# Removing the debug modes from the trunk and folding the program builder into the entry point

A Trainium2 kernel in raw Bass, reviewed for correctness before it was run.

## The reference

~~~python
import jax, jax.numpy as jnp
from jax import lax
import numpy as np
D_MODEL = 1024
BATCH = 1
SEQ = 512
DEPTH = 2
D_MIX = D_MODEL
POOL_WINDOWS = (2, 4, 8, 16)
POOL_GROUPS = len(POOL_WINDOWS)
POOL_WIDTH = D_MIX // 4
POOL_CH = POOL_WIDTH // POOL_GROUPS
SG_HEADS = 4
SG_WIDTH = D_MIX // 4
SG_DIM = SG_WIDTH // SG_HEADS
SG_CHUNK = 128
MLA_HEADS = 8
MLA_WIDTH = D_MIX - POOL_WIDTH - SG_WIDTH
V_DIM = MLA_WIDTH // MLA_HEADS
QK_NOPE = 64
QK_ROPE = 32
Q_LORA = D_MODEL // 4
KV_LORA = D_MODEL // 8
ROPE_THETA = 10000.0
Q_BLOCK = 128
ATTN_SCALE = (QK_NOPE + QK_ROPE) ** -0.5
IN_SPLITS = (POOL_WIDTH,
             POOL_WIDTH + SG_WIDTH,
             POOL_WIDTH + 2 * SG_WIDTH,
             POOL_WIDTH + 2 * SG_WIDTH + Q_LORA,
             POOL_WIDTH + 2 * SG_WIDTH + Q_LORA + KV_LORA)
N_IN = POOL_WIDTH + 2 * SG_WIDTH + Q_LORA + KV_LORA + QK_ROPE
N_EXPERTS = 64
TOP_K = 8
N_EXPERT_GROUPS = 8
TOPK_GROUPS = 4
EXPERT_FF = D_MODEL // 4
SHARED_FF = EXPERT_FF
ROUTED_SCALE = 2.5
EXPERT_BLOCK = 128
EPS = 1e-6
MAX_POS_OFFSET = 1024
kernel_name = 'hymba_pool_sgu_mla_moe_adaln'
def _rms_norm(x, gain=None):
    xf = x.astype(jnp.float32)
    y = xf * lax.rsqrt(jnp.mean(xf * xf, axis=-1, keepdims=True) + EPS)
    if gain is not None:
        y = y * gain.astype(jnp.float32)
    return y.astype(x.dtype)
def _ada_norm(x, shift, scale):
    return _rms_norm(x) * (1 + scale) + shift
def _pool_mixer(a, w_pool, pool_scale):
    b, s, _ = a.shape
    af = a.astype(jnp.float32)
    csum = jnp.cumsum(af, axis=1)
    t = jnp.arange(1, s + 1, dtype=jnp.float32)[:, None]
    means = []
    for g, w in enumerate(POOL_WINDOWS):
        cg = csum[..., g * POOL_CH:(g + 1) * POOL_CH]
        lag = jnp.pad(cg, ((0, 0), (w, 0), (0, 0)))[:, :s]
        means.append((cg - lag) / jnp.minimum(t, float(w)))
    d = (jnp.stack(means, axis=2) - af.reshape(b, s, POOL_GROUPS, POOL_CH)).astype(a.dtype)
    y = jnp.einsum('bsgc,gcd->bsgd', d, w_pool).reshape(b, s, POOL_WIDTH)
    return y * pool_scale
def _spatial_gating(u, v, w_spatial, b_spatial):
    b, s, _ = u.shape
    u = jax.nn.gelu(u)
    vf = jax.nn.gelu(v).astype(jnp.float32)
    mu = jnp.mean(vf, axis=-1, keepdims=True)
    var = jnp.mean(jnp.square(vf - mu), axis=-1, keepdims=True)
    vn = ((vf - mu) * lax.rsqrt(var + EPS)).astype(v.dtype)
    vn = vn.reshape(b, s // SG_CHUNK, SG_CHUNK, SG_HEADS, SG_DIM)
    causal = jnp.tril(jnp.ones((SG_CHUNK, SG_CHUNK), w_spatial.dtype))
    mixed = jnp.einsum('htk,bnkhd->bnthd', w_spatial * causal, vn) + b_spatial.T[:, :, None]
    return u * mixed.reshape(b, s, SG_WIDTH)
def _rope(x, cos, sin):
    half = x.shape[-1] // 2
    xf = x.astype(jnp.float32)
    x1, x2 = xf[..., :half], xf[..., half:]
    return jnp.concatenate([x1 * cos - x2 * sin, x2 * cos + x1 * sin], axis=-1).astype(x.dtype)
def _latent_attention(cq, ckv, k_pe, positions, g_q, w_uq, g_kv, w_ukv):
    b, s, _ = cq.shape
    q = (_rms_norm(cq, g_q) @ w_uq).reshape(b, s, MLA_HEADS, QK_NOPE + QK_ROPE)
    kv = (_rms_norm(ckv, g_kv) @ w_ukv).reshape(b, s, MLA_HEADS, QK_NOPE + V_DIM)
    q_nope, q_pe = q[..., :QK_NOPE], q[..., QK_NOPE:]
    k_nope, v = kv[..., :QK_NOPE], kv[..., QK_NOPE:]
    inv_freq = ROPE_THETA ** (-jnp.arange(0, QK_ROPE, 2, dtype=jnp.float32) / QK_ROPE)
    ang = positions.astype(jnp.float32)[..., None] * inv_freq
    cos, sin = jnp.cos(ang), jnp.sin(ang)
    q_pe = _rope(q_pe, cos[:, :, None], sin[:, :, None])
    k_pe = _rope(k_pe, cos, sin)
    outs = []
    for i in range(s // Q_BLOCK):
        q0, k_end = i * Q_BLOCK, (i + 1) * Q_BLOCK
        scores = (jnp.einsum('bqhd,bkhd->bhqk', q_nope[:, q0:k_end], k_nope[:, :k_end])
                  + jnp.einsum('bqhr,bkr->bhqk', q_pe[:, q0:k_end], k_pe[:, :k_end])
                  ).astype(jnp.float32) * ATTN_SCALE
        causal = jnp.arange(k_end)[None, :] <= (q0 + jnp.arange(Q_BLOCK))[:, None]
        probs = jax.nn.softmax(jnp.where(causal, scores, -jnp.inf), axis=-1).astype(v.dtype)
        outs.append(jnp.einsum('bhqk,bkhd->bqhd', probs, v[:, :k_end]))
    return jnp.concatenate(outs, axis=1).reshape(b, s, MLA_WIDTH)
def _token_mixer(h, positions, w_in, w_pool, pool_scale, w_spatial, b_spatial,
                 g_q, w_uq, g_kv, w_ukv, w_out):
    a, u, v, cq, ckv, k_pe = jnp.split(h @ w_in, IN_SPLITS, axis=-1)
    y = jnp.concatenate([
        _pool_mixer(a, w_pool, pool_scale),
        _spatial_gating(u, v, w_spatial, b_spatial),
        _latent_attention(cq, ckv, k_pe, positions, g_q, w_uq, g_kv, w_ukv),
    ], axis=-1)
    return y @ w_out
def _swiglu(x, w_gate, w_up, w_down):
    return (jax.nn.silu(x @ w_gate) * (x @ w_up)) @ w_down
def _route(xf, w_router, router_bias):
    t = xf.shape[0]
    per_group = N_EXPERTS // N_EXPERT_GROUPS
    scores = jax.nn.sigmoid((xf @ w_router).astype(jnp.float32))
    sel = scores + router_bias.astype(jnp.float32)
    group_score = lax.top_k(sel.reshape(t, N_EXPERT_GROUPS, per_group), 2)[0].sum(-1)
    top_groups = lax.top_k(group_score, TOPK_GROUPS)[1]
    group_mask = jax.nn.one_hot(top_groups, N_EXPERT_GROUPS).sum(1) > 0
    sel = jnp.where(jnp.repeat(group_mask, per_group, axis=1), sel, -jnp.inf)
    top_idx = lax.top_k(sel, TOP_K)[1]
    top_w = jnp.take_along_axis(scores, top_idx, axis=-1)
    top_w = top_w / jnp.sum(top_w, axis=-1, keepdims=True) * ROUTED_SCALE
    return top_idx, top_w
def _routed_experts(xf, top_idx, top_w, w_gate, w_up, w_down):
    t, d = xf.shape
    n_assign = t * TOP_K
    flat_e = top_idx.reshape(-1)
    order = jnp.argsort(flat_e)
    e_sorted = flat_e[order]
    tok_sorted = (order // TOP_K).astype(jnp.int32)
    w_sorted = top_w.reshape(-1)[order].astype(xf.dtype)
    counts = jnp.bincount(flat_e, length=N_EXPERTS)
    padded = (counts + EXPERT_BLOCK - 1) // EXPERT_BLOCK * EXPERT_BLOCK
    pad_end = jnp.cumsum(padded)
    pad_start = pad_end - padded
    start = jnp.cumsum(counts) - counts
    dest = pad_start[e_sorted] + jnp.arange(n_assign) - start[e_sorted]
    n_blocks = -(-(n_assign + N_EXPERTS * (EXPERT_BLOCK - 1)) // EXPERT_BLOCK)
    n_rows = n_blocks * EXPERT_BLOCK
    row_tok = jnp.full((n_rows,), t, jnp.int32).at[dest].set(tok_sorted)
    row_w = jnp.zeros((n_rows,), xf.dtype).at[dest].set(w_sorted)
    block_e = jnp.minimum(
        jnp.searchsorted(pad_end, jnp.arange(n_blocks) * EXPERT_BLOCK, side='right'),
        N_EXPERTS - 1)
    x_rows = jnp.concatenate([xf, jnp.zeros((1, d), xf.dtype)], axis=0)[row_tok]
    x_rows = x_rows.reshape(n_blocks, EXPERT_BLOCK, d)
    def expert_block(args):
        xb, e = args
        return _swiglu(xb, w_gate[e], w_up[e], w_down[e])
    y_rows = lax.map(expert_block, (x_rows, block_e)).reshape(n_rows, d)
    return jax.ops.segment_sum(y_rows * row_w[:, None], row_tok, num_segments=t + 1)[:t]
def _moe(h, w_router, router_bias, w_gate, w_up, w_down, ws_gate, ws_up, ws_down):
    b, s, d = h.shape
    xf = h.reshape(b * s, d)
    top_idx, top_w = _route(xf, w_router, router_bias)
    y = _routed_experts(xf, top_idx, top_w, w_gate, w_up, w_down) + _swiglu(xf, ws_gate, ws_up, ws_down)
    return y.reshape(b, s, d)
def setup_inputs(seed: int = 0) -> dict:
    key = jax.random.key(seed)
    ks = jax.random.split(key, 26)
    L = DEPTH
    f32 = jnp.float32
    def nrm(k, shape, fan_in, mult=1.0):
        return jax.random.normal(k, shape, f32) * (mult * fan_in ** -0.5)
    def gain(k, shape):
        return 1.0 + 0.02 * jax.random.normal(k, shape, f32)
    offsets = jax.random.randint(ks[2], (BATCH, 1), 0, MAX_POS_OFFSET, dtype=jnp.int32)
    positions = offsets + jnp.arange(SEQ, dtype=jnp.int32)[None, :]
    return {
        'x': jax.random.normal(ks[0], (BATCH, SEQ, D_MODEL), f32),
        'c': jax.random.normal(ks[1], (BATCH, D_MODEL), f32),
        'positions': positions,
        'w_ada': nrm(ks[3], (L, D_MODEL, 6 * D_MODEL), D_MODEL, 0.5),
        'b_ada': 0.02 * jax.random.normal(ks[4], (L, 6 * D_MODEL), f32),
        'w_in': nrm(ks[5], (L, D_MODEL, N_IN), D_MODEL),
        'w_pool': nrm(ks[6], (L, POOL_GROUPS, POOL_CH, POOL_CH), POOL_CH),
        'pool_scale': gain(ks[7], (L, POOL_WIDTH)),
        'w_spatial': nrm(ks[8], (L, SG_HEADS, SG_CHUNK, SG_CHUNK), SG_CHUNK),
        'b_spatial': gain(ks[9], (L, SG_HEADS, SG_CHUNK)),
        'g_q': gain(ks[10], (L, Q_LORA)),
        'w_uq': nrm(ks[11], (L, Q_LORA, MLA_HEADS * (QK_NOPE + QK_ROPE)), Q_LORA),
        'g_kv': gain(ks[12], (L, KV_LORA)),
        'w_ukv': nrm(ks[13], (L, KV_LORA, MLA_HEADS * (QK_NOPE + V_DIM)), KV_LORA),
        'w_out': nrm(ks[14], (L, D_MIX, D_MODEL), D_MIX),
        'w_router': nrm(ks[15], (L, D_MODEL, N_EXPERTS), D_MODEL),
        'router_bias': 0.01 * jax.random.normal(ks[16], (L, N_EXPERTS), f32),
        'w_gate': nrm(ks[17], (L, N_EXPERTS, D_MODEL, EXPERT_FF), D_MODEL),
        'w_up': nrm(ks[18], (L, N_EXPERTS, D_MODEL, EXPERT_FF), D_MODEL),
        'w_down': nrm(ks[19], (L, N_EXPERTS, EXPERT_FF, D_MODEL), EXPERT_FF),
        'ws_gate': nrm(ks[20], (L, D_MODEL, SHARED_FF), D_MODEL),
        'ws_up': nrm(ks[21], (L, D_MODEL, SHARED_FF), D_MODEL),
        'ws_down': nrm(ks[22], (L, SHARED_FF, D_MODEL), SHARED_FF),
        'final_gain': gain(ks[23], (D_MODEL,)),
    }
def reference(x, c, positions, w_ada, b_ada, w_in, w_pool, pool_scale, w_spatial, b_spatial,
              g_q, w_uq, g_kv, w_ukv, w_out, w_router, router_bias, w_gate, w_up, w_down,
              ws_gate, ws_up, ws_down, final_gain):
    cond = jax.nn.silu(c)
    for l in range(DEPTH):
        mod = (cond @ w_ada[l] + b_ada[l])[:, None, :]
        shift1, scale1, gate1, shift2, scale2, gate2 = jnp.split(mod, 6, axis=-1)
        h = _ada_norm(x, shift1, scale1)
        x = x + gate1 * _token_mixer(h, positions, w_in[l], w_pool[l], pool_scale[l],
                                     w_spatial[l], b_spatial[l], g_q[l], w_uq[l],
                                     g_kv[l], w_ukv[l], w_out[l])
        h = _ada_norm(x, shift2, scale2)
        x = x + gate2 * _moe(h, w_router[l], router_bias[l], w_gate[l], w_up[l], w_down[l],
                             ws_gate[l], ws_up[l], ws_down[l])
    return _rms_norm(x, final_gain)
_drawn_inputs = setup_inputs
def setup_inputs(seed=0):
    import zlib
    import numpy as np
    out = dict(_drawn_inputs(seed))
    spreads = {}
    factors = {'b_spatial': 2.807, 'g_q': 7.034, 'g_kv': 3.618, 'final_gain': 2.908}
    for name, (base, spread) in spreads.items():
        noise = np.random.default_rng([zlib.crc32(name.encode()), seed]).standard_normal(out[name].shape)
        drawn = base * np.exp(spread * noise) if base else spread * noise
        out[name] = __import__('jax').numpy.asarray(drawn.astype(out[name].dtype))
    for name, factor in factors.items():
        out[name] = (out[name] * factor).astype(out[name].dtype)
    return out
~~~

## The kernel before

This version passed the check below.

Parts that the change does not touch are left out, as marked.

~~~python
from contextlib import ExitStack
import numpy as np
import concourse.bass as bass
from concourse import mybir
ALU = mybir.AluOpType
ACT = mybir.ActivationFunctionType
AX = mybir.AxisListType.X
F32 = mybir.dt.float32
F32R = mybir.dt.float32r
BF16 = mybir.dt.bfloat16
I32 = mybir.dt.int32
U32 = mybir.dt.uint32
P = 128
D = 1024
DC = D // P
T = 512
TJ = T // P
DEPTH = 2
WINDOWS = (2, 4, 8, 16)
GROUP = 64
HEADS, NOPE, ROPE, VDIM = 8, 64, 32, 64
QK = NOPE + ROPE
SCALE = QK ** -0.5
SGH = 4
NIN = 1184
COL_A, COL_U, COL_V, COL_CQ, COL_CKV, COL_PE = 0, 256, 512, 768, 1024, 1152
QL = 256
E, TOPK, NG, PER_G, TOPG = 64, 8, 8, 8, 4
FF = 256
EPS = 1e-6
MAX_BLOCKS = T * TOPK // P + E * (P - 1) // P
MAX_PAIRS = (MAX_BLOCKS + 1) // 2
MIN_PAIRS = T * TOPK // P // 2
LEAST = 4
NTAB = 2 * MAX_PAIRS + 2
NO_SLOT = 65536.0
MASKED = -1.0e30
TAKEN = -2.0e30
PI = float(np.pi)
CONST = {}
def lay_constants():
    parts, at = [], 0
    def put(name, a):
        nonlocal at
        a = np.asarray(a, np.float32).reshape(a.shape[0], -1)
        full = np.zeros((P, a.shape[1]), np.float32)
        full[: a.shape[0]] = a
        CONST[name] = (at, a.shape[1])
        parts.append(full)
        at += a.shape[1]
    k, t = np.arange(P)[:, None], np.arange(P)[None, :]
    put("ident", np.eye(P))
    put("ones", np.ones((P, P)))
    put("before", k < t)
    put("upto", k <= t)
    put("causal", np.where(t <= k, 0.0, MASKED))
    band = np.zeros((P, 4, 3, P))
    for g, w in enumerate(WINDOWS):
        inside = (k <= t) & (k > t - w)
        band[:, g, 0] = inside / np.minimum(t + 1, w) - (k == t)
        band[:, g, 1] = inside / w - (k == t)
        band[:, g, 2] = (k - P > t - w) / w
    put("band", band)
    put("slots", np.broadcast_to(t, (P, P)))
    put("lower_group", np.broadcast_to(np.arange(8)[None, :] < np.arange(8)[:, None], (P, 8, 8)))
    put("token", k + P * np.arange(TJ)[None, :] - NO_SLOT)
    put("block", np.broadcast_to(np.arange(NTAB), (P, NTAB)))
    put("even", np.broadcast_to(2 * np.arange(MAX_PAIRS + 1), (P, MAX_PAIRS + 1)))
    put("steps", np.broadcast_to(P * np.arange(TJ), (P, TJ)))
    freq = (10000.0 ** (-np.arange(0, ROPE, 2, dtype=np.float64) / ROPE)).astype(np.float32)
    put("freq", np.concatenate([np.zeros(NOPE), freq, freq, np.zeros(P - QK)])[:, None])
    put("eps", np.full((P, 1), EPS))
    put("zero", np.zeros((P, 1)))
    return np.concatenate(parts, axis=1)
lay_constants()
NCONST = sum(n for _, n in CONST.values())
def wait(eng, sem, value):
    if isinstance(value, int) and value <= 0:
        return
    eng.wait_ge(sem, value)
def later(s, n):
    return not isinstance(s.n, int) or s.n >= n
class Step:
    def __init__(self, half, par):
        self.half, self.par = half, par
        self.n = half * 2 + par
    def __add__(self, k):
        return Step(self.half + (self.par + k) // 2, (self.par + k) % 2)
def trunk(nc, ins, out, scratch, debug=None):
    x_in, c_in, positions = ins["x"], ins["c"], ins["positions"]
    h2_dram, y_dram = scratch
    stack = ExitStack()
    with stack:
        def sb_in(where, name, shape, dt=F32):
            return where.enter_context(nc.sbuf_tensor(name, shape, dt))
        def sb(name, shape, dt=F32):
            return sb_in(stack, name, shape, dt)
        def sem(name):
            return stack.enter_context(nc.semaphore(name))
        const = sb("const", [P, NCONST])
        def cst(name, rows=P):
            at, n = CONST[name]
            return const[0:rows, at:at + n]
        ident, ones = cst("ident"), cst("ones")
        x = sb("x", [P, TJ, D])
        mod = sb("mod", [P, 6, D])
        rotary = sb("rotary", [P, 2, T])
        cos, sin = rotary[:, 0, :], rotary[:, 1, :]
        h = sb("h", [P, 2, D])
        hT = sb("hT", [P, DC, T])
        mixT = sb("mixT", [P, DC, T])
        stat = sb("stat", [P, 32])
        identb = sb("identb", [P, P], BF16)
        causalb = sb("causalb", [P, P], BF16)
        SHIFT1, SCALE1, GATE1, SHIFT2, SCALE2, GATE2 = range(6)
        bank = [stack.enter_context(nc.psum_tensor(f"bank{i}", [P, 512], F32)) for i in range(8)]
        def dram(name, l):
            return ins[name][bass.ds(l, 1)]
        gathered_dma = [sem(f"gathered_dma{i}") for i in range(2)]
        scattered_dma = [sem(f"scattered_dma{i}") for i in range(2)]
        s_start = sem("s_start")
        s_final_load, s_final, s_out = sem("s_final_load"), sem("s_final"), sem("s_out")
        start_block = nc.Block()
        with start_block as block:
            @block.sync
            def _(sp):
                sp.dma_start(const[:], ins["const"]).then_inc(s_start, 16)
                sp.dma_start(x[:], x_in.rearrange("o (j p) n -> p (o j) n", p=P)).then_inc(s_start, 16)
                sp.dma_start(hT[:, 0, :].bitcast(I32), positions.to_broadcast([P, T])).then_inc(s_start, 16)
            @block.vector
            def _(dve):
                done = [48]
                def link(i):
                    done[0] += 1
                    i.then_inc(s_start, 1)
                    dve.wait_ge(s_start, done[0])
                dve.wait_ge(s_start, 48)
                link(dve.tensor_copy(identb[:], ident))
                link(dve.tensor_copy(causalb[:], cst("causal")))
                ang, turns, red = hT[:, 1, :], hT[:, 2, :], hT[:, 3, :]
                link(dve.tensor_copy(red, hT[:, 0, :].bitcast(I32)))
                link(dve.tensor_scalar(ang, red, cst("freq"), None, ALU.mult))
                MAGIC = 1.5 * 2.0 ** 23
                TURN1, TURN2 = 6.28125, float(np.float32(2 * np.pi - 6.28125))
                for shift, to in ((0.0, sin), (0.25, cos)):
                    link(dve.tensor_scalar(turns, ang, 1.0 / (2 * PI), shift, ALU.mult, ALU.add))
                    link(dve.tensor_scalar(turns, turns, MAGIC, None, ALU.add))
                    link(dve.tensor_scalar(turns, turns, -MAGIC, None, ALU.add))
                    link(dve.scalar_tensor_tensor(out=red, in0=turns, scalar=-TURN1, in1=ang, op0=ALU.mult, op1=ALU.add))
                    link(dve.scalar_tensor_tensor(out=red, in0=turns, scalar=-TURN2, in1=red, op0=ALU.mult, op1=ALU.add))
                    link(dve.tensor_scalar(red, red, shift * 2 * PI, None, ALU.add))
                    link(dve.tensor_scalar(to, red, PI, -PI, ALU.min, ALU.max))
            @block.scalar
            def _(act):
                act.wait_ge(s_start, 48 + 4 + 14)
                act.activation(sin, sin, ACT.Sin).then_inc(s_start, 1)
                act.activation(cos, cos, ACT.Sin).then_inc(s_start, 1)
                act.wait_ge(s_start, 48 + 4 + 16)
        cum_pairs = nc.gpsimd.alloc_register("cum_pairs")
        nc.gpsimd.reg_mov(cum_pairs, 0)
        layers = stack.enter_context(ExitStack())
        l = layers.enter_context(nc.Fori(0, DEPTH if debug is None else 1))
        mixer(nc, ins, l, locals())
        if debug != "mixer":
            experts(nc, ins, l, locals())
        layers.close()
        with nc.Block() as block:
            gain = mod[:, 0, :]
            @block.sync
            def _(sp):
                if debug is None:
                    sp.dma_start(gain, ins["final_gain"].rearrange("(o n) -> o n", o=1).to_broadcast([P, D])).then_inc(s_final_load, 16)
                else:
                    sp.dma_start(gain, x[:, 0, :]).then_inc(s_final_load, 16)
                for j in range(TJ):
                    sp.wait_ge(s_final, 11 + j)
                    sp.dma_start(out.rearrange("o (j p) n -> p (o j) n", p=P)[:, j, :], x[:, j, :]).then_inc(s_out, 16)
                sp.wait_ge(s_out, 16 * TJ)
            @block.scalar
            def _(act):
                for j in range(TJ):
                    act.activation(hT[:, 2 * j:2 * j + 2, :].rearrange("p a n -> p (a n)"), x[:, j, :], ACT.Square,
                                   accum_out=stat[:, j:j + 1]).then_inc(s_final, 1)
                act.wait_ge(s_final, TJ)
                act.activation(stat[:, 4:8], stat[:, 0:4], ACT.Sqrt, bias=cst("eps"), scale=1.0 / D).then_inc(s_final, 1)
            @block.vector
            def _(dve):
                dve.wait_ge(s_final, 5)
                dve.reciprocal(stat[:, 8:12], stat[:, 4:8]).then_inc(s_final, 5)
                dve.wait_ge(s_final, 10)
                dve.wait_ge(s_final_load, 16)
                for j in range(TJ):
                    if debug is None:
                        dve.scalar_tensor_tensor(out=x[:, j, :], in0=x[:, j, :], scalar=stat[:, 8 + j:9 + j], in1=gain,
                                                 op0=ALU.mult, op1=ALU.mult).then_inc(s_final, 1)
                    else:
                        dve.nop().then_inc(s_final, 1)
def clear(nc, sems):
    nums = [s.num for s in sems]
    assert max(nums) - min(nums) + 1 == len(nums)
    nc.all_engine_barrier(sems_to_clear=range(min(nums), max(nums) + 1))
def mixer(nc, ins, l, v):
    const, cst, x, mod, cos, sin, h, hT, mixT, stat, bank, dram = (
        v[k] for k in "const cst x mod cos sin h hT mixT stat bank dram".split())
    ident, ones, identb, causalb = v["ident"], v["ones"], v["identb"], v["causalb"]
    SHIFT1, SCALE1, GATE1 = 0, 1, 2
    with ExitStack() as stack:
        def sb(name, shape, dt=F32):
            return stack.enter_context(nc.sbuf_tensor(name, shape, dt))
        sems = []
        def sem(name):
            sems.append(stack.enter_context(nc.semaphore(name)))
            return sems[-1]
        w_in = sb("w_in_sb", [P, DC, NIN])
        w_out = w_in[:].rearrange("p a b -> p (a b)")[:, 0:DC * D].rearrange("p (m n) -> p m n", m=DC)
        w_uq = sb("w_uq_sb", [P, 2, HEADS, QK])
        w_uq_rot = sb("w_uq_rot", [P, 2, HEADS, QK])
        w_k_rot = sb("w_k_rot", [P, DC, QK])
        w_ukv = sb("w_ukv_sb", [P, HEADS, NOPE + VDIM])
        w_sp = sb("w_sp", [P, SGH, P])
        w_spT = sb("w_spT", [P, SGH, P])
        b_sp = sb("b_sp", [1, SGH, P])
        w_pool = sb("w_pool_sb", [P, 2, P])
        pool_scale = sb("pool_scale_sb", [P, 2])
        g_q, g_kv = sb("g_q_sb", [P, 2]), sb("g_kv_sb", [P, 1])
        cond = sb("cond", [P, 2, DC])
        a_sb, v_sb = sb("a_sb", [P, TJ, 256]), sb("v_sb", [P, TJ, 256])
        latent = sb("latent", [P, 3, T])
        q_sb, k_sb = sb("q_sb", [QK, 2, T]), sb("k_sb", [QK, 2, T])
        k_pe = mixT[:, 0:2, :]
        tmp = sb("tmp", [P, 2, T])
        b_row = v["rotary"][0:1, :, :]
        acc = sb("acc", [P, 2, 512])
        w_ada = sb("w_ada_sb", [P, 2, DC // 2, 512])
        rs = sb("rs", [P, 4 * HEADS * TJ])
        bn = sb("bn", [P, TJ, 8])
        v_att = hT[:, 0:4, :].rearrange("p j (h d) -> p j h d", h=HEADS)
        o_att = hT[:, 4:8, :]
        probs = h[:, :, 0:512]
        probsT = h[:, :, 512:1024]
        dT = tmp
        d_small, d_in, d_mid, d_out = sem("d_small"), sem("d_in"), sem("d_mid"), sem("d_out")
        d_ada = [sem("d_ada0"), sem("d_ada1")]
        d_row = [sem("d_row0"), sem("d_row1")]
        s_cond, s_ms, s_rms, s_link, s_alink = sem("s_cond"), sem("s_ms"), sem("s_rms"), sem("s_link"), sem("s_alink")
        s_unit, s_acc, s_modps, s_mod = sem("s_unit"), sem("s_acc"), sem("s_modps"), sem("s_mod")
        s_h, s_hTps, s_hT = sem("s_h"), sem("s_hTps"), sem("s_hT")
        s_rot, s_av, s_ave, s_vg = sem("s_rot"), sem("s_av"), sem("s_ave"), sem("s_vg")
        s_proj, s_pe, s_u, s_lat = sem("s_proj"), sem("s_pe"), sem("s_u"), sem("s_lat")
        s_sq, s_ssq, s_root, s_norm = sem("s_sq"), sem("s_ssq"), sem("s_root"), sem("s_norm")
        s_vn, s_wsT, s_wsTe, s_mixed, s_sg = sem("s_vn"), sem("s_wsT"), sem("s_wsTe"), sem("s_mixed"), sem("s_sg")
        s_dT, s_dTe, s_yT, s_yTe = sem("s_dT"), sem("s_dTe"), sem("s_yT"), sem("s_yTe")
# ... lines 253 to 257 left out
        N_SOFT = HEADS * TJ
        with nc.Block() as block:
            @block.sync
            def _(sp):
                def ada(u):
# ... lines 263 to 265 left out
                    if half == 0:
                        wait(sp, s_modps, q - 1)
                        sp.dma_start(b_row[:, q % 2, :], dram("b_ada", l)[:, q * 512:q * 512 + 512]).then_inc(d_row[q % 2], 16)
                sp.dma_start(cond[:, 0, :], ins["c"].rearrange("o (p c) -> p (o c)", c=DC)).then_inc(d_small, 16)
                ada(0)
                ada(1)
# ... lines 272 to 308 left out
            def _(act):
                act.wait_ge(d_small, 16)
                act.activation(cond[:, 1, :], cond[:, 0, :], ACT.Silu).then_inc(s_cond, 1)
                for j in range(TJ):
                    act.activation(mixT[:, 2 * j:2 * j + 2, :].rearrange("p a n -> p (a n)"), x[:, j, :], ACT.Square,
                                   accum_out=stat[:, j:j + 1]).then_inc(s_ms, 1)
                act.wait_ge(s_ms, TJ)
                act.activation(stat[:, 4:8], stat[:, 0:4], ACT.Sqrt, bias=cst("eps"), scale=1.0 / D).then_inc(s_rms, 1)
                def mod_out(q):
                    act.wait_ge(s_modps, q + 1)
                    bias = 1.0 if q // 2 in (SCALE1, 4) else 0.0
                    act.activation(mod[:, q // 2, (q % 2) * 512:(q % 2) * 512 + 512], bank[7][:], ACT.Copy, bias=bias).then_inc(s_mod, 1)
                for q in range(4):
# ... lines 322 to 334 left out
                for n in range(2):
                    act.wait_ge(s_ssq, n + 1)
                    act.activation(tmp[:, n, :], bank[4 + n][:], ACT.Sqrt, bias=cst("eps"), scale=1.0 / (QL if n == 0 else P)).then_inc(s_root, 1)
                for j in range(TJ):
                    act.wait_ge(s_vn, j + 1)
# ... lines 340 to 367 left out
            def _(dve):
# ... lines 369 to 373 left out
                def ada(q):
# ... lines 375 to 377 left out
                    for half in range(2):
                        u = 2 * q + half
                        dve.wait_ge(d_ada[u % 2], 16 * (u // 2 + 1))
                        for c in range(4):
                            w, s = w_ada[:, u % 2, c, :], cond[:, 1, 4 * half + c:4 * half + c + 1]
                            if half == 0 and c == 0:
                                i = dve.tensor_scalar(acc[:, q % 2, :], w, s, None, ALU.mult)
                            else:
                                i = dve.scalar_tensor_tensor(out=acc[:, q % 2, :], in0=w, scalar=s, in1=acc[:, q % 2, :], op0=ALU.mult, op1=ALU.add)
                            if c < 3:
                                link(i)
                            else:
                                i.then_inc(s_unit, 1)
                                dve.wait_ge(s_unit, u + 1)
# ... lines 392 to 405 left out
                dve.wait_ge(s_rms, 1)
                link(dve.reciprocal(stat[:, 8:12], stat[:, 4:8]))
                dve.wait_ge(s_mod, 4)
                for j in range(TJ):
                    wait(dve, s_hTps, j - 1)
                    link(dve.scalar_tensor_tensor(out=h[:, j % 2, :], in0=x[:, j, :], scalar=stat[:, 8 + j:9 + j], in1=mod[:, SCALE1, :], op0=ALU.mult, op1=ALU.mult))
                    dve.tensor_tensor(h[:, j % 2, :], h[:, j % 2, :], mod[:, SHIFT1, :], ALU.add).then_inc(s_h, 1)
                for j in range(TJ):
# ... lines 414 to 420 left out
                R = slice(NOPE, QK)
# ... lines 422 to 434 left out
                for m in range(3):
                    g = g_q[:, m:m + 1] if m < 2 else g_kv[:, 0:1]
                    i = dve.scalar_tensor_tensor(out=latent[:, m, :], in0=latent[:, m, :], scalar=g, in1=tmp[:, m // 2, :], op0=ALU.mult, op1=ALU.mult)
                i.then_inc(s_norm, 1)
# ... lines 439 to 443 left out
                dve.tensor_tensor(w_spT[:], bank[6][:].rearrange("p (h t) -> p h t", h=SGH),
                                  cst("upto").unsqueeze(1).to_broadcast([P, SGH, P]), ALU.mult).then_inc(s_wsTe, 1)
                for m in range(2):
                    dve.wait_ge(s_dT, m + 1)
# ... lines 448 to 476 left out
                for i in range(TJ):
                    dst = o_att[:, i, :].rearrange("p (h d) -> p h d", d=VDIM)
                    dve.tensor_tensor(dst, dst, sums[:, :, i].unsqueeze(2).to_broadcast([P, HEADS, VDIM]), ALU.mult).then_inc(s_o, 1)
                dve.wait_ge(s_mod, 6)
                for j in range(TJ):
# ... lines 482 to 487 left out
            def _(pe):
# ... lines 489 to 533 left out
                for m in range(2):
                    for gg in range(2):
                        g = 2 * m + gg
                        for j in range(TJ):
                            dst = bank[2 + m][64 * gg:64 * gg + 64, j * P:j * P + P]
                            kind = 0 if j == 0 else 1
                            i = pe.matmul(dst, a_sb[:, j, g * 64:g * 64 + 64], const[:, at + (g * 3 + kind) * P:at + (g * 3 + kind + 1) * P],
                                          start=True, stop=j == 0)
                            if j:
                                i = pe.matmul(dst, a_sb[:, j - 1, g * 64:g * 64 + 64], const[:, at + (g * 3 + 2) * P:at + (g * 3 + 3) * P],
                                              start=False, stop=True)
                    i.then_inc(s_dT, 1)
# ... lines 546 to 564 left out
                def project(hd):
                    if hd == 0:
# ... lines 567 to 569 left out
                        pe.wait_ge(s_vatte, TJ)
                    else:
                        pe.wait_ge(s_q, hd)
                        pe.wait_ge(s_k, hd)
# ... lines 574 to 633 left out
def experts(nc, ins, l, v):
    cst, x, mod, h, hT, mixT, stat, bank, dram = (v[k] for k in "cst x mod h hT mixT stat bank dram".split())
    ident, ones, cum_pairs = v["ident"], v["ones"], v["cum_pairs"]
    h2_dram, y_dram, gathered_dma, scattered_dma = v["h2_dram"], v["y_dram"], v["gathered_dma"], v["scattered_dma"]
    SHIFT2, SCALE2, GATE2 = 3, 4, 5
    with ExitStack() as stack:
        def sb(name, shape, dt=F32):
            return stack.enter_context(nc.sbuf_tensor(name, shape, dt))
        sems = []
        def sem(name):
            sems.append(stack.enter_context(nc.semaphore(name)))
            return sems[-1]
        raw_gu = [sb(f"raw_gu{i}", [P, 2, DC, FF]) for i in range(2)]
        raw_d = [sb(f"raw_d{i}", [P, 2, D]) for i in range(2)]
# ... lines 648 to 655 left out
        with ExitStack() as early:
            def sbe(name, shape):
                return early.enter_context(nc.sbuf_tensor(name, shape, F32))
# ... lines 659 to 689 left out
        s_ysum = sem("s_ysum")
        h2_rows = h2_dram.rearrange("(j p) n -> p j n", p=P)
        y_rows = y_dram.rearrange("(k j p) n -> p k j n", p=P, j=TJ)
        wg, wu, wd = ins["w_gate"], ins["w_up"], ins["w_down"]
        bank_g, bank_t, bank_y, bank_a, bank_l = bank[0:2], bank[2:4], bank[4:6], bank[6], bank[7]
        def expert_of(eng, s):
            return eng.value_load(block_expert[0:1, bass.ds(s.n, 1)], min_val=0, max_val=E - 1)
        def steps(eng, step):
            for n in range(3):
                step(Step(n // 2, n % 2))
            more = eng.value_load(more_pairs[0:1, 0:1], min_val=MIN_PAIRS - LEAST, max_val=MAX_PAIRS - LEAST) + (LEAST - 1)
            with eng.Fori(1, MAX_PAIRS - 1) as i:
                with eng.If(i < more):
                    step(Step(i, 1))
                    step(Step(i + 1, 0))
            step(Step(more, 1), last=True)
            return Step(more + 1, 0)
        with nc.Block() as block:
            @block.sync
            def _(sp):
                sp.dma_start(w_router[:], dram("w_router", l).rearrange("o (p c) e -> p (o c) e", c=DC)).then_inc(s_w, 16)
                sp.dma_start(bias[:], dram("router_bias", l).to_broadcast([P, E])).then_inc(s_w, 16)
                sp.dma_start(ws_g[:], dram("ws_gate", l).rearrange("o (p c) f -> p (o c) f", c=DC)).then_inc(d_ws, 16)
                sp.dma_start(ws_u[:], dram("ws_up", l).rearrange("o (p c) f -> p (o c) f", c=DC)).then_inc(d_ws, 16)
                sp.dma_start(ws_d[:], dram("ws_down", l).rearrange("o (p c) n -> p (o c) n", c=2)).then_inc(d_ws, 16)
                for j in range(TJ):
                    sp.wait_ge(s_h, j + 1)
                    sp.dma_start(h2_rows[:, j, :], h[:, j % 2, :]).then_inc(s_h2[j % 2], 16)
                sp.wait_ge(s_table, 1)
                def step(s, last=False):
# ... lines 720 to 728 left out
                for j in range(TJ):
                    for half in range(2):
                        u = 2 * j + half
                        wait(sp, s_ysum, u - 1)
                        sp.dma_start(raw_gu[half][:].rearrange("p a c f -> p (a c f)").rearrange("p (k n) -> p k n", k=4),
                                     y_rows[:, 4 * half:4 * half + 4, j, :]).then_inc(y_in[half], 16)
            @block.gpsimd
            def _(pool):
                bound_h, bound_y = pool.to_reg(T - 1), pool.to_reg(TOPK * T - 1)
                pool.wait_ge(s_sx, 2 * TJ)
                for i in range(2):
# ... lines 740 to 742 left out
                pool.wait_ge(s_h2[1], 16 * TJ // 2)
                before = pool.snap(cum_pairs, min_val=0, max_val=DEPTH * (MAX_PAIRS + 1))
                def gather(s):
                    wait(pool, s_turn, s.n - 1)
                    pool.wait_ge(s_gidx, s.n + 1)
                    pool.nop().then_inc(s_started, 1)
                    pool.indirect_dma_start(out=hb[s.par], out_offset=None, in_=h2_dram,
                                            in_offset=bass.IndirectOffsetOnAxis(ap=gidx[s.par][:, 0:1].bitcast(U32), axis=0),
                                            bounds_check=bound_h, oob_is_err=False).then_inc(gathered_dma[s.par], 16)
                def gathered(s):
                    pool.wait_ge(gathered_dma[s.par], (before + s.half + 1 + (l if s.par == 0 else 0)) * 16)
                    pool.nop().then_inc(s_gathered, 1)
                def scatter(s):
                    pool.wait_ge(s_sidx, s.n + 1)
                    pool.wait_ge(s_yout, s.n + 1)
                    pool.nop().then_inc(s_started, 1)
                    pool.indirect_dma_start(out=y_dram, in_=yb[s.par], in_offset=None,
                                            out_offset=bass.IndirectOffsetOnAxis(ap=sidx[s.par][:, 0:1].bitcast(U32), axis=0),
                                            bounds_check=bound_y, oob_is_err=False).then_inc(scattered_dma[s.par], 16)
                def scattered(s):
                    pool.wait_ge(scattered_dma[s.par], (before + s.half + 1) * 16)
                    pool.nop().then_inc(s_scattered, 1)
                gather(Step(0, 0))
                gather(Step(0, 1))
# ... lines 767 to 781 left out
            def _(act):
                for j in range(TJ):
                    act.activation(mixT[:, 2 * j:2 * j + 2, :].rearrange("p a n -> p (a n)"), x[:, j, :], ACT.Square,
                                   accum_out=stat[:, j:j + 1]).then_inc(s_ms, 1)
                act.wait_ge(s_ms, TJ)
                act.activation(stat[:, 4:8], stat[:, 0:4], ACT.Sqrt, bias=cst("eps"), scale=1.0 / D).then_inc(s_rms, 1)
                for j in range(TJ):
                    act.wait_ge(s_hTps, j + 1)
# ... lines 790 to 801 left out
                def part_hi(k, s):
                    act.wait_ge((raw_gu_in, raw_gu_in, raw_d_in)[k][s.par], (s.half + 1) * (32 if k < 2 else 16))
                    if k < 2:
                        act.activation(w_hi[k][:].rearrange("p c g f -> p g c f"), raw_gu[s.par][:, :, 4 * k:4 * k + 4, :], ACT.Copy).then_inc(hi[k], 1)
                    else:
                        act.activation(w_hi[2][:], raw_d[s.par][:], ACT.Copy).then_inc(hi[2], 1)
                def turned_hi(s):
# ... lines 809 to 841 left out
            def _(dve):
# ... lines 843 to 847 left out
                dve.wait_ge(s_rms, 1)
                link(dve.reciprocal(stat[:, 8:12], stat[:, 4:8]))
                for j in range(TJ):
                    wait(dve, s_hTps, j - 1)
                    wait(dve, s_h2[j % 2], 16 * (j // 2))
                    link(dve.scalar_tensor_tensor(out=h[:, j % 2, :], in0=x[:, j, :], scalar=stat[:, 8 + j:9 + j], in1=mod[:, SCALE2, :], op0=ALU.mult, op1=ALU.mult))
                    dve.tensor_tensor(h[:, j % 2, :], h[:, j % 2, :], mod[:, SHIFT2, :], ALU.add).then_inc(s_h, 1)
                score, sel_score, junk, chosen, weight, left = (rt[:, k] for k in range(6))
                grouped = [P, TJ, NG, PER_G]
                def by_group(a):
                    return a.rearrange("p j (g e) -> p j g e", g=NG)
                dve.wait_ge(s_score, 1)
                dve.wait_ge(s_w, 32)
                link(dve.tensor_tensor(sel_score, score, bias[:].unsqueeze(1).to_broadcast([P, TJ, E]), ALU.add))
                for j in range(TJ):
                    for g in range(NG):
# ... lines 864 to 867 left out
                better, ties = junk, left
                this = group.unsqueeze(3).to_broadcast(grouped)
                for j in range(TJ):
                    this, other = group[:, j, :].unsqueeze(2).to_broadcast([P, NG, NG]), group[:, j, :].unsqueeze(1).to_broadcast([P, NG, NG])
                    dve.tensor_tensor(by_group(better)[:, j], other, this, ALU.is_gt)
                    i = dve.tensor_tensor(by_group(ties)[:, j], other, this, ALU.is_equal)
                link(i)
                link(dve.tensor_tensor(ties, ties, cst("lower_group").unsqueeze(1).to_broadcast([P, TJ, E]), ALU.mult))
                link(dve.tensor_tensor(better, better, ties, ALU.add))
                keep = small[:, 32:64].rearrange("p (j g) -> p j g", j=TJ)
# ... lines 878 to 880 left out
                def spread(a):
                    return a.rearrange("p (q o) -> p q o", o=1).to_broadcast([P, TJ * NG, PER_G])
                flat = [a.rearrange("p j (g e) -> p (j g) e", g=NG) for a in (sel_score, left)]
                link(dve.tensor_tensor(flat[0], flat[0], spread(small[:, 32:64]), ALU.mult))
# ... lines 885 to 894 left out
                link(dve.tensor_scalar(small[:, 4:8], small[:, 4:8], 2.5, None, ALU.mult))
                dve.tensor_tensor(meta[:, :, :, 2], weight, small[:, 4:8].unsqueeze(2).to_broadcast([P, TJ, E]), ALU.mult)
                dve.wait_ge(s_count, 1)
                link(dve.tensor_scalar(small[0:E, 8:12], cst("steps", E), bank[5][0:E, 256:257], None, ALU.is_lt))
# ... lines 899 to 934 left out
                def select(s):
                    e = expert_of(dve, s)
                    wait(dve, s_list, s.n)
                    dve.scalar_tensor_tensor(out=sel, in0=cst("slots").unsqueeze(1).to_broadcast([P, TJ, P]),
                                             scalar=rank_off[:, bass.ds(s.n, 1)],
                                             in1=rank[:, bass.ds(e, 1), :].rearrange("p e j -> p (e j)").unsqueeze(2).to_broadcast([P, TJ, P]),
                                             op0=ALU.add, op1=ALU.is_equal).then_inc(s_sel, 1)
                def listing(s):
# ... lines 943 to 946 left out
                def part_lo(k, s):
                    dve.wait_ge(hi[k], s.n + 1)
                    if k < 2:
                        dve.tensor_tensor(w_lo[k][:].rearrange("p c g f -> p g c f"), raw_gu[s.par][:, :, 4 * k:4 * k + 4, :],
                                          w_hi[k][:].bitcast(F32).rearrange("p c g f -> p g c f"), ALU.subtract).then_inc(lo[k], 1)
                    else:
                        dve.tensor_tensor(w_lo[2][:], raw_d[s.par][:], w_hi[2][:].bitcast(F32), ALU.subtract).then_inc(lo[2], 1)
                def turned_lo(s):
# ... lines 955 to 996 left out
            def _(pe):
# ... lines 998 to 1035 left out
                for j in range(TJ):
                    for k in range(j + 1):
                        i = pe.matmul(bank[6][:, j * E:j * E + E], cst("before") if k == j else ones, chosen[:, k, :], start=k == 0, stop=k == j)
                i.then_inc(s_ranks, 1)
                for j in range(TJ):
# ... lines 1041 to 1063 left out
                    i.then_inc(s_list, 1)
                def turn(s):
                    pe.wait_ge(s_gathered, s.n + 1)
                    wait(pe, s_hb_lo, s.n)
                    for c in range(DC):
                        i = pe.transpose(bank_t[c // 4][:, (c % 4) * P:(c % 4) * P + P], hb[s.par][:, c:D:DC], ident)
                    i.then_inc(s_turn, 1)
                def product(dst, a_hi, a_lo, b_hi, b_lo, first, last):
                    pe.matmul(dst, a_hi, b_hi, start=first, stop=False)
                    pe.matmul(dst, a_hi, b_lo, start=False, stop=False)
                    return pe.matmul(dst, a_lo, b_hi, start=False, stop=last)
                def gate_up(s):
                    pe.wait_ge(s_hb_lo, s.n + 1)
                    wait(pe, s_act, s.n - 1)
                    for k in range(2):
                        pe.wait_ge(lo[k], s.n + 1)
                        for c in range(4):
                            cc = 4 * k + c
                            i = product(bank_g[s.par][:], hbT_hi[:, cc, :], hbT_lo[:, cc, :],
                                        w_hi[k][:, c].rearrange("p g f -> p (g f)"), w_lo[k][:, c].rearrange("p g f -> p (g f)"), cc == 0, cc == DC - 1)
                        i.then_inc((s_gu_half, s_gu)[k], 1)
                def down(s):
                    pe.wait_ge(s_aT_lo, s.n + 1)
                    pe.wait_ge(lo[2], s.n + 1)
                    wait(pe, s_yout, s.n)
                    for c in range(2):
                        for b in range(2):
                            w = slice(512 * b, 512 * b + 512)
                            i = product(bank_y[b][:], actT_hi[:, c, :], actT_lo[:, c, :], w_hi[2][:, c, w], w_lo[2][:, c, w], c == 0, c == 1)
                    i.then_inc(s_down, 1)
                def turn_act(s):
                    pe.wait_ge(s_act, s.n + 1)
                    wait(pe, s_aT_lo, s.n)
                    for c in range(2):
                        i = pe.transpose(bank_a[:, c * P:c * P + P], act_b[:, c:FF:2], ident)
                    i.then_inc(s_actT, 1)
                pe.wait_ge(s_table, 1)
                pe.wait_ge(s_sx, 2 * TJ)
                list_block(Step(0, 0))
                list_block(Step(0, 1))
                turn(Step(0, 0))
                def step(s, last=False):
                    gate_up(s)
                    if not last:
                        turn(s + 1)
                        list_block(s + 2)
                    if later(s, 1):
                        down(s + -1)
                    turn_act(s)
                end = steps(pe, step)
                down(end + -1)
        clear(nc, sems)
_NAMES = ["x", "c", "positions", "w_ada", "b_ada", "w_in", "w_pool", "pool_scale", "w_spatial", "b_spatial", "g_q", "w_uq",
          "g_kv", "w_ukv", "w_out", "w_router", "router_bias", "w_gate", "w_up", "w_down", "ws_gate", "ws_up", "ws_down",
          "final_gain"]
def build(arrays, debug=None):
    import concourse.bacc as bacc
    nc = bacc.Bacc("TRN2", target_bir_lowering=False, num_devices=1)
    ins = {n: nc.dram_tensor(f"in_{n}", a.shape, mybir.dt.from_np(a.dtype), kind="ExternalInput").ap() for n, a in arrays.items()}
    out = nc.dram_tensor("out_0", (1, T, D), F32, kind="ExternalOutput").ap()
    h2 = nc.dram_tensor("h2_rows", (T, D), F32, kind="Internal").ap()
    y = nc.dram_tensor("y_rows", (TOPK * T, D), F32, kind="Internal").ap()
    trunk(nc, ins, out, (h2, y), debug)
    return nc
def kernel(**inputs):
    from concourse.bass_utils import run_bass_kernel_spmd
    arrays = {n: np.ascontiguousarray(inputs[n]) for n in _NAMES}
    arrays["const"] = lay_constants()
    nc = build(arrays)
    r = run_bass_kernel_spmd(nc, [{f"in_{n}": a for n, a in arrays.items()}], core_ids=[0])
    return r.results[0]["out_0"]
~~~

## The change

The kernel carried a `debug` argument that could stop after the mixer, run a single layer and skip the final normalisation. The change removes that argument and keeps only the full path: two layers, each a mixer followed by the experts, then the gained RMS norm. The separate `build` helper is merged into `kernel`, which now declares the DRAM tensors, traces the trunk and launches the run itself. The instructions for the full model are meant to stay as they were.

~~~diff
--- before.py
+++ after.py
@@ -85,9 +85,9 @@
         self.half, self.par = half, par
         self.n = half * 2 + par
     def __add__(self, k):
         return Step(self.half + (self.par + k) // 2, (self.par + k) % 2)
-def trunk(nc, ins, out, scratch, debug=None):
+def trunk(nc, ins, out, scratch):
     x_in, c_in, positions = ins["x"], ins["c"], ins["positions"]
     h2_dram, y_dram = scratch
     stack = ExitStack()
     with stack:
@@ -158,21 +158,17 @@
                 act.wait_ge(s_start, 48 + 4 + 16)
         cum_pairs = nc.gpsimd.alloc_register("cum_pairs")
         nc.gpsimd.reg_mov(cum_pairs, 0)
         layers = stack.enter_context(ExitStack())
-        l = layers.enter_context(nc.Fori(0, DEPTH if debug is None else 1))
+        l = layers.enter_context(nc.Fori(0, DEPTH))
         mixer(nc, ins, l, locals())
-        if debug != "mixer":
-            experts(nc, ins, l, locals())
+        experts(nc, ins, l, locals())
         layers.close()
         with nc.Block() as block:
             gain = mod[:, 0, :]
             @block.sync
             def _(sp):
-                if debug is None:
-                    sp.dma_start(gain, ins["final_gain"].rearrange("(o n) -> o n", o=1).to_broadcast([P, D])).then_inc(s_final_load, 16)
-                else:
-                    sp.dma_start(gain, x[:, 0, :]).then_inc(s_final_load, 16)
+                sp.dma_start(gain, ins["final_gain"].rearrange("(o n) -> o n", o=1).to_broadcast([P, D])).then_inc(s_final_load, 16)
                 for j in range(TJ):
                     sp.wait_ge(s_final, 11 + j)
                     sp.dma_start(out.rearrange("o (j p) n -> p (o j) n", p=P)[:, j, :], x[:, j, :]).then_inc(s_out, 16)
                 sp.wait_ge(s_out, 16 * TJ)
@@ -189,13 +185,10 @@
                 dve.reciprocal(stat[:, 8:12], stat[:, 4:8]).then_inc(s_final, 5)
                 dve.wait_ge(s_final, 10)
                 dve.wait_ge(s_final_load, 16)
                 for j in range(TJ):
-                    if debug is None:
-                        dve.scalar_tensor_tensor(out=x[:, j, :], in0=x[:, j, :], scalar=stat[:, 8 + j:9 + j], in1=gain,
-                                                 op0=ALU.mult, op1=ALU.mult).then_inc(s_final, 1)
-                    else:
-                        dve.nop().then_inc(s_final, 1)
+                    dve.scalar_tensor_tensor(out=x[:, j, :], in0=x[:, j, :], scalar=stat[:, 8 + j:9 + j], in1=gain,
+                                             op0=ALU.mult, op1=ALU.mult).then_inc(s_final, 1)
 def clear(nc, sems):
     nums = [s.num for s in sems]
     assert max(nums) - min(nums) + 1 == len(nums)
     nc.all_engine_barrier(sems_to_clear=range(min(nums), max(nums) + 1))
@@ -1115,20 +1108,17 @@
         clear(nc, sems)
 _NAMES = ["x", "c", "positions", "w_ada", "b_ada", "w_in", "w_pool", "pool_scale", "w_spatial", "b_spatial", "g_q", "w_uq",
           "g_kv", "w_ukv", "w_out", "w_router", "router_bias", "w_gate", "w_up", "w_down", "ws_gate", "ws_up", "ws_down",
           "final_gain"]
-def build(arrays, debug=None):
+def kernel(**inputs):
     import concourse.bacc as bacc
+    from concourse.bass_utils import run_bass_kernel_spmd
+    arrays = {n: np.ascontiguousarray(inputs[n]) for n in _NAMES}
+    arrays["const"] = lay_constants()
     nc = bacc.Bacc("TRN2", target_bir_lowering=False, num_devices=1)
     ins = {n: nc.dram_tensor(f"in_{n}", a.shape, mybir.dt.from_np(a.dtype), kind="ExternalInput").ap() for n, a in arrays.items()}
     out = nc.dram_tensor("out_0", (1, T, D), F32, kind="ExternalOutput").ap()
-    h2 = nc.dram_tensor("h2_rows", (T, D), F32, kind="Internal").ap()
-    y = nc.dram_tensor("y_rows", (TOPK * T, D), F32, kind="Internal").ap()
-    trunk(nc, ins, out, (h2, y), debug)
-    return nc
-def kernel(**inputs):
-    from concourse.bass_utils import run_bass_kernel_spmd
-    arrays = {n: np.ascontiguousarray(inputs[n]) for n in _NAMES}
-    arrays["const"] = lay_constants()
-    nc = build(arrays)
+    h2_rows = nc.dram_tensor("h2_rows", (T, D), F32, kind="Internal").ap()
+    y_rows = nc.dram_tensor("y_rows", (TOPK * T, D), F32, kind="Internal").ap()
+    trunk(nc, ins, out, (h2_rows, y_rows))
     r = run_bass_kernel_spmd(nc, [{f"in_{n}": a for n, a in arrays.items()}], core_ids=[0])
     return r.results[0]["out_0"]
~~~

## The check

The check is the build for the chip, then a run in the instruction-level simulator with its race detector on. The run must end, and the outputs must be finite and agree with the reference within bounds. The ways it can end:

A. it passes
B. a data race: two accesses to the same memory (SBUF, PSUM or DRAM) that nothing orders, a PSUM bank conflict among them
C. a semaphore race: a wait that different increments can meet, or an increment or clear that is not ordered with a wait and can change what the wait sees
D. deadlock or hang: instructions wait on each other for ever, whether the build finds the cycle, the simulator stops, or the run times out
E. NaN or inf turns up in an output or on the way
F. wrong values: finite, but they differ from the reference by more than the check allows
G. a read of memory that was never written or still holds another tile's data, or an access out of bounds
H. the build refuses the kernel: no space, an operand or instruction that the hardware rules do not allow, or a check of the builder such as low-precision accumulation
I. the chip stops the program with an error

## The review, before the run

The earlier version passed, and `kernel` called `build(arrays)` with `debug=None`. The question is whether the new text emits a different program from the old one under `debug=None`.

**Loop and calls.** `nc.Fori(0, DEPTH if debug is None else 1)` evaluated to `nc.Fori(0, DEPTH)`, which is what stands now. `if debug != "mixer"` was true, so `experts` ran, and it is now called unconditionally at the same indentation between `mixer` and `layers.close()`. Both layers are still traced once inside the hardware loop. `cum_pairs` is still allocated and zeroed before the loop.

**`locals()`.** `mixer` and `experts` receive `v = locals()`, which now lacks the key `debug`. The visible reads are `const cst x mod cos sin h hT mixT stat bank dram`, `ident`, `ones`, `identb`, `causalb`, `rotary`, `cum_pairs`, `h2_dram`, `y_dram`, `gathered_dma` and `scattered_dma`. All are still bound in `trunk` before the calls. A hidden `v["debug"]` in a left-out line would raise a KeyError. Nothing visible suggests one, and neither function has a debug branch in the shown code.

**Final block, semaphore counts.**
- ACT adds four increments to `s_final` (squares), waits for `TJ` = 4, and adds one (root), giving 5.
- DVE waits for 5, adds 5 with the reciprocal, and waits for 10.
- It then adds one per tile, giving 11 to 14.
- SP waits for `11 + j`, that is 11, 12, 13 and 14. All four come from one in-order engine, so no other increment can meet a wait early.
- `s_final_load` receives 16 from one DMA and DVE waits for 16.
- `s_out` receives 4 × 16 = 64 and SP waits for `16 * TJ` = 64.
- These three semaphores are used once, after the loop, so they need no clear.

**Final block, memory.**
- `gain` is `mod[:, 0, :]`, which the load overwrites. The last layer ends with `clear(nc, sems)`, an all-engine barrier, so earlier reads of `mod` are finished. DVE reads it only after `s_final_load` reaches 16.
- `x[:, j, :]` is read by the ACT squares and rewritten by DVE after `s_final` reaches 10, which requires all the squares. SP stores it only after that tile's increment.
- `stat[:, 8:12]` is written by the reciprocal and read as the scalar after the wait for 10. That wait is needed even on one engine: the VectorE page of the Trainium skill says the pipeline drain does not protect a read after a write.
- The scratch for the squares is `hT[:, 2 * j:2 * j + 2, :]`, which is 2 × 512 = 1024 elements, equal to `D`. The four slices are disjoint and fill the 8 rows of `hT`.
- The removed `else` branches (a DMA of `x` into `gain`, and `dve.nop()`) were never traced under `debug=None`.

**Entry point.** `arrays["const"]` is set before the `ins` comprehension, so `ins["const"]` exists for the start block. `nc`, `ins` and `out` are made in the same order with the same tensor names. The Python variables `h2` and `y` became `h2_rows` and `y_rows`, but the DRAM names, shapes `(T, D)` and `(TOPK * T, D)`, and kind are unchanged. The tuple `(h2_rows, y_rows)` unpacks in `trunk` as `h2_dram, y_dram` in the right order. The names `h2_rows` and `y_rows` inside `experts` are separate locals. `bacc` and `run_bass_kernel_spmd` are both imported before use. The new `trunk` signature has four parameters and the single call passes four arguments. The visible code calls `build` nowhere else.

**Start block.** It is untouched. Three loads give 48, DVE adds 4 + 14 to reach 66, ACT waits for 66, adds 2 and waits for 68.

**Banks, numerics, space.** No SBUF tensor, PSUM bank, matmul flag, dtype or wait changed in the mixer or the experts. Races, accuracy and capacity are therefore those of the passing version.

The place that deserves the least trust is the dictionary handed over by `locals()`, since a stray lookup of the removed name could sit in an unseen line. The visible unpacking makes that unlikely.

Chances: A 97%, B 0.5%, C 0.4%, D 0.4%, E 0.2%, F 0.5%, G 0.2%, H 0.6%, I 0.2%.

Forecast: A.

## The result

The version passed the check.

## Which parts matter

Each of these was run through the same check:

- the change without its part at lines 89 to 89 (from `def trunk(nc, ins, out, scratch, debug=None):`) of the kernel before: passed the check

## Why

The version holds because it traces the same program that the earlier, passing version traced when `kernel` called `build(arrays)` with `debug=None`. Every removed branch was either never taken in that mode or chose the text that remains. This is a reading of the diff. No run compared the two instruction streams.

**Loop.** `DEPTH if debug is None else 1` was already `DEPTH`. `experts(nc, ins, l, locals())` still stands between `mixer(nc, ins, l, locals())` and `layers.close()`, so both layers run both halves. Had the dedent carried that call past `layers.close()`, it would have left the loop, and the experts would no longer have run once per layer (not run).

**The `locals()` dictionary.** Removing the parameter also removes the key `debug` from `v`. The full version built and passed, so nothing on the traced path of `mixer` or `experts`, left-out lines included, needs that key.

The run that keeps `def trunk(nc, ins, out, scratch, debug=None):` and takes the rest of the change also passed. In it the parameter is an unused default, because the new call `trunk(nc, ins, out, (h2_rows, y_rows))` passes four arguments. The signature edit is therefore only tidying. The opposite slip, dropping the parameter while leaving one `if debug is None:` in the body, would raise a NameError while tracing (not run).

**Final block.** The counts on `s_final` close without help from the removed branches:
- ACT's squares add 4, then `act.wait_ge(s_final, TJ)` holds, and the root makes 5.
- The DVE waits for 5, and the reciprocal's `.then_inc(s_final, 5)` makes 10.
- The four products make 11 to 14, and SP waits for `11 + j`.

The old debug branch used `dve.nop().then_inc(s_final, 1)` to keep this count. Its removal is safe because the increment on the real product stays inside `for j in range(TJ)`. If `.then_inc(s_final, 1)` had gone with the branch, SP would wait for 11 for ever (not run).

**`gain`.** It reuses `mod[:, 0, :]`. The load comes after `clear(nc, sems)` of the last layer, which calls `nc.all_engine_barrier`. The DVE reads it only after `dve.wait_ge(s_final_load, 16)`.

**Entry point.** `arrays["const"] = lay_constants()` comes before the comprehension that makes `ins`, so `ins["const"]` exists for the start block. Placed after it, the start block's lookup would raise a KeyError (not run). The second call of `lay_constants()` rewrites `CONST` with the same offsets, because `at` starts again at 0.

**Scratch tensors.** `(h2_rows, y_rows)` unpacks as `h2_dram, y_dram`. Swapped, `y_dram` would have 512 rows. Then `"(k j p) n -> p k j n"` with `p=P, j=TJ` gives k = 1, and the slice `4 * half:4 * half + 4` would leave the tensor (not run).

The evidence does not separately test the order of the entry point's lines or the indentation of the `experts` call. Those rest on the pass of the whole change and on reading.

## On a chip

The change appears to emit no new instruction, so what the check leaves open about a chip run is what it left open for the earlier version. The Trainium skill's page "PSUM — Partial Sum Buffer" says that within one runtime process PSUM data and written-bits persist from whatever kernel ran before on that core, so a simulator run from a fresh state does not cover every starting state. Nothing shown is a run on a chip.

## The review in hindsight

The forecast was right. The deciding step was to fix the old mode first: "The question is whether the new text emits a different program from the old one under `debug=None`." Each removed branch was then evaluated at that value.

The counts were worked out with real numbers: 5, 10, then 11 to 14 on `s_final`, and 66 and 68 on `s_start`. They agree with the code.

The review named the `locals()` dictionary as the place of least trust, since an unseen line might look up `v["debug"]`. The pass of the full version closes that. The run that keeps the parameter, where the key would still be present, passes too and so shows no dependence on it in either direction.

One slip was left unexamined: whether the second call of `lay_constants()` in `kernel` disturbs `CONST`. It does not, because `at` and `parts` are local and the offsets come out the same. That call was also in the earlier version, so the omission cost nothing.

## What to carry to other kernels

When a mode flag is removed, evaluate every branch at the value that the passing run used, and compare what remains line by line, increments on semaphores included. Where a helper receives `locals()`, a removed or renamed variable is a removed key, so check the names the helper reads. When a builder function is folded into its caller, check that each dictionary is complete before it is iterated, and that tuples unpack in the old order. Dropping a parameter that no caller passes and that nothing reads, by name or through `locals()`, should leave the traced program as it was; here the run that kept the parameter passed as well.
